# A change to a kernel

A Trainium2 kernel in Tile. Each change is traced through the code before it is run; then its result is given, and at the end why.

## The inputs

From the reference program:

~~~python
D_MODEL = 1024
BATCH = 1
SEQ = 1024
DEPTH = 1
DEC_BATCH = 1
DEC_SEQ = 1024
PAST_LEN = 128
N_META = 16
GRID_W = 64
HEAD_DIM = 64
N_Q_HEADS = 8
N_KV_HEADS = 2
ATTN_WIDTH = N_Q_HEADS * HEAD_DIM
KV_WIDTH = N_KV_HEADS * HEAD_DIM
LRU_WIDTH = D_MODEL - ATTN_WIDTH
LRU_BLOCKS = 8
LRU_BLOCK_W = LRU_WIDTH // LRU_BLOCKS
IN_WIDTH = ATTN_WIDTH + 2 * KV_WIDTH + 2 * LRU_WIDTH
CONV_W = 4
CONV_LEFT = 2
LRU_C = 8.0
ROPE_AXIS_DIM = HEAD_DIM // 2
ROPE_THETA = 10000.0
Q_BLOCK = 128
FFN_HIDDEN = -(-8 * D_MODEL // (3 * 256)) * 256
EPS = 1e-6
kernel_name = "hymba_griffin_axial_gqa_encoder"
_drawn_inputs = setup_inputs
def setup_inputs(seed: int = 0) -> dict:
    key = jax.random.key(seed)
    ks = jax.random.split(key, 24)
    f32 = jnp.float32
    nrm = lambda k, shape, scale: scale * jax.random.normal(k, shape, f32)
    gain = lambda k, shape: 1.0 + 0.02 * jax.random.normal(k, shape, f32)
    u = jax.random.uniform(ks[14], (DEPTH, 2, LRU_WIDTH), f32, minval=0.9, maxval=0.999)
    s = u ** (1.0 / LRU_C)
    lru_lam = jnp.log(s) - jnp.log1p(-s)
    return {
        "x_prompt": jax.random.normal(ks[0], (BATCH, SEQ, D_MODEL), f32),
        "x_sample": jax.random.normal(ks[1], (DEC_BATCH, DEC_SEQ, D_MODEL), f32),
        "meta_tokens": nrm(ks[2], (N_META, D_MODEL), 1.0),
        "norm_mix_g": gain(ks[3], (DEPTH, D_MODEL)),
        "w_in": nrm(ks[4], (DEPTH, D_MODEL, IN_WIDTH), D_MODEL ** -0.5),
        "q_norm_g": gain(ks[5], (DEPTH, HEAD_DIM)),
        "k_norm_g": gain(ks[6], (DEPTH, HEAD_DIM)),
        "conv_w": nrm(ks[7], (DEPTH, CONV_W, LRU_WIDTH), CONV_W ** -0.5),
        "conv_b": nrm(ks[8], (DEPTH, LRU_WIDTH), 0.01),
        "lru_w_a": nrm(ks[9], (DEPTH, 2, LRU_BLOCKS, LRU_BLOCK_W, LRU_BLOCK_W), LRU_BLOCK_W ** -0.5),
        "lru_b_a": nrm(ks[10], (DEPTH, 2, LRU_WIDTH), 0.01),
        "lru_w_x": nrm(ks[11], (DEPTH, 2, LRU_BLOCKS, LRU_BLOCK_W, LRU_BLOCK_W), LRU_BLOCK_W ** -0.5),
        "lru_b_x": nrm(ks[12], (DEPTH, 2, LRU_WIDTH), 0.01),
        "lru_lam": lru_lam,
        "attn_out_g": gain(ks[15], (DEPTH, ATTN_WIDTH)),
        "lru_out_g": gain(ks[16], (DEPTH, LRU_WIDTH)),
        "w_out": nrm(ks[17], (DEPTH, D_MODEL, D_MODEL), D_MODEL ** -0.5),
        "norm_ffn_g": gain(ks[18], (DEPTH, D_MODEL)),
        "w_gate_up": nrm(ks[19], (DEPTH, D_MODEL, 2 * FFN_HIDDEN), D_MODEL ** -0.5),
        "w_down": nrm(ks[20], (DEPTH, FFN_HIDDEN, D_MODEL), FFN_HIDDEN ** -0.5),
        "final_norm_g": gain(ks[21], (D_MODEL,)),
    }
def setup_inputs(seed=0):
    import zlib
    import numpy as np
    out = dict(_drawn_inputs(seed))
    spreads = {}
    factors = {'q_norm_g': 4.66,
     'k_norm_g': 4.675,
     'lru_b_a': 21.95,
     'lru_b_x': 8.0,
     'attn_out_g': 14.993,
     'lru_out_g': 15.025,
     'norm_ffn_g': 5.18,
     'final_norm_g': 7.489}
    for name, (base, spread) in spreads.items():
        noise = np.random.default_rng([zlib.crc32(name.encode()), seed]).standard_normal(out[name].shape)
        drawn = base * np.exp(spread * noise) if base else spread * noise
        out[name] = __import__('jax').numpy.asarray(drawn.astype(out[name].dtype))
    for name, factor in factors.items():
        out[name] = (out[name] * factor).astype(out[name].dtype)
    return out
~~~

## The kernel

This version passes the check below. Parts that the changes do not touch are left out, as marked.

~~~python
from contextlib import ExitStack
import concourse.bass as bass
import concourse.tile as tile
from concourse import mybir
from concourse._compat import with_exitstack
from concourse.masks import make_identity
F32 = mybir.dt.float32
F32R = mybir.dt.float32r
AF = mybir.ActivationFunctionType
ALU = mybir.AluOpType
AX = mybir.AxisListType
PSUM = bass.MemoryType.PSUM
P = 128
D = 1024
KD = D // P
NT = 1024
TT = NT // P
NM = 16
L = NT + NM
HD = 64
NH = 8
NKV = 2
LW = 512
CT = LW // P
# ... lines 25 to 39 left out
class Engine:
# ... lines 41 to 48 left out
    def __init__(self, eng, kind, plan):
        self.eng, self.kind, self.plan, self.free, self.sqrt = eng, kind, plan, 0.0, False
        self.cold, self.win, self.busy = True, 0, 0.0
    def clock(self, start, cost):
        while start >= (self.win + 1) * self.WINDOW:
# ... lines 54 to 59 left out
    def __getattr__(self, op):
        fn = getattr(self.eng, op)
        def emit(*args, **kw):
            plan = self.plan
# ... lines 64 to 68 left out
            ins = [a for a in aps if not any(a is o for o in aps[:1])]
            start = plan.ready(ins, outs)
            if op == "dma_start":
                start = max(start, plan.now, plan.dma)
                plan.dma = start + cols(out) * out.shape[0] * 4 / 340e3 + 0.1
                end = plan.end
                plan.done(ins, outs, plan.dma + 1.8)
                plan.end = end
                return fn(*args, **kw)
            if self.kind == "pe" and plan.depth == 0:
                plan.pace(max(start, self.free))
                start = plan.ready(ins, outs)
# ... lines 81 to 93 left out
            else:
                self.free = max(self.free, start, plan.now)
            self.free += cost
            plan.done(ins, outs, self.free + self.SYNC)
            if self.kind == "pe":
                plan.now = max(plan.now, self.free)
            return fn(*args, **kw)
        return emit
class Plan:
    LEAD = 0.3
    def __init__(self):
        self.now = self.end = self.dma = 0.0
        self.depth = 0
        self.tasks = []
        self.tiles = {}
        self.slots = {}
        self.last = {}
        self.bufs = {"rope_sm": 1, "_sm_": 4, "_ps_g_": 5, "_ps_d_": 3}
    @staticmethod
    def key(ap):
        dims = list(ap.ap)
        lo = ap.offset % dims[0][0] if dims[0][0] else ap.offset
        hi = lo + 1
        for st, n in dims[1:]:
            if st > 0:
                hi += st * (n - 1)
            else:
                lo += st * (n - 1)
        p0 = ap.offset // dims[0][0] if dims[0][0] else 0
        st, n = dims[1] if len(dims) > 2 else (0, 1)
        w = hi - lo - st * (n - 1)
        if not (w < st and n > 1):
            st, n, w = 0, 1, hi - lo
        return ap.tensor, (lo, hi, p0, p0 + dims[0][1], st, n, w)
# ... lines 128 to 135 left out
    def slot_free(self, tile):
        names = self.slots.get(tile.cap_key, ())
        n = next((n for tag, n in self.bufs.items() if tag in str(tile.cap_key)), 1)
        return self.last[names[-n]] if len(names) >= n else 0.0
    def ready(self, ins, outs):
        t = 0.0
        for aps, k in ((ins, 0), (outs, 1)):
            for ap in aps:
# ... lines 144 to 147 left out
                if d is None:
# ... lines 149 to 155 left out
    def done(self, ins, outs, end):
        self.end = max(self.end, end)
        for aps, k in ((ins, 1), (outs, 0)):
            for ap in aps:
# ... lines 160 to 162 left out
                if tile.name not in self.tiles:
                    self.slots.setdefault(tile.cap_key, []).append(tile.name)
# ... lines 165 to 167 left out
    def pace(self, start):
        while True:
            t = min((e[0] for e in self.tasks), default=1e9)
            if t > start:
                break
            self.now = max(self.now, t)
            self.tick()
    def spawn(self, g, wait=0.0):
        self.tasks.append([self.now + wait, g])
        return g
    def tick(self, us=0.0):
        self.now += us
        for e in list(self.tasks):
            if e[0] <= self.now + 1e-6:
                end, self.end = self.end, 0.0
                self.depth += 1
                try:
                    wait = next(e[1])
                    e[0] = max(self.now + 0.05, self.end - self.LEAD) if wait is None else self.now + wait
                except StopIteration:
                    self.tasks.remove(e)
                self.depth -= 1
# ... lines 190 to 199 stand in the diff
        while self.tasks:
            self.finish(*[e[1] for e in self.tasks])
@with_exitstack
def hymba_kernel(ctx, tc, ins, outs, dbg=None):
    nc = tc.nc
    plan = Plan()
    pe, act, dve, pool = (Engine(e, k, plan) for e, k in (
        (nc.tensor, "pe"), (nc.scalar, "act"), (nc.vector, "dve"), (nc.gpsimd, "pool")))
    sync = Engine(nc.sync, "sync", plan)
    spawn, tick, live, wait_for, finish, drain = (
        plan.spawn, plan.tick, plan.live, plan.wait_for, plan.finish, plan.drain)
    sb = ctx.enter_context(tc.tile_pool(name="sb", bufs=1))
    ctx.enter_context(tc.manual_schedule())
    def slot(tag, shape, dt=F32, name=None):
        return sb.tile(shape, dt, tag=tag, name=name or tag)
    def fv(ap):
        return ap.bitcast(F32)
    def dump(name, ap):
        if dbg is not None and name in dbg:
# ... lines 219 to 221 left out
    ones2 = sb.tile([P, 2], F32, name="ones2")
    dve.memset(ones2, 1.0)
    onec = ones2[:, 0:1]
    negh = sb.tile([P, TT], F32, name="negh")
    dve.memset(negh, -0.5)
    sm = ctx.enter_context(tc.tile_pool(name="sm", bufs=4))
    ropeC = {n: sb.tile([P, TT, HD], F32, name="ropeC" + n) for n in "qk"}
    ropeS = {n: sb.tile([P, TT, HD], F32, name="ropeS" + n) for n in "qk"}
    gk_b = sb.tile([P, HD], F32, name="gk_b")
    meta_lru = sb.tile([P, CT, NM], F32, name="meta_lru")
    convw = sb.tile([P, CT, 4], F32, name="convw")
    convb = sb.tile([P, CT], F32, name="convb")
    hb_a = sb.tile([P, 2, CT], F32, name="hb_a")
    hb_x = sb.tile([P, 2, CT], F32, name="hb_x")
    c2 = sb.tile([P, 2, CT], F32, name="c2")
    c2n = sb.tile([P, 2, CT], F32, name="c2n")
    c2d = sb.tile([P, 2, CT], F32, name="c2d")
    g_att = sb.tile([P, CT], F32, name="g_att")
    g_lru = sb.tile([P, CT], F32, name="g_lru")
# ... lines 241 to 244 left out
    def setup_rope(T_, arena):
# ... lines 246 to 251 left out
        rs = arena2[:, 512:1024].rearrange("p (t d) -> p t d", d=HD)
        sync.dma_start(out=rc, in_=ins["rope"][0].rearrange("(t p) d -> p t d", p=P))
        sync.dma_start(out=rs, in_=ins["rope"][1].rearrange("(t p) d -> p t d", p=P))
        yield 8.0
        for nm, g, scale in (("k", gk_b, 1.0), ("q", gq_b, 0.125)):
# ... lines 257 to 261 left out
            pool.tensor_tensor(ropeC[nm], rc, gs[:, None, :].to_broadcast([P, TT, HD]), ALU.mult)
            yield
            gv = gs.rearrange("p (a b c) -> p a b c", a=2, b=2)
            for a in range(2):
                for b in range(2):
                    c0 = a * 32 + b * 16
                    pool.tensor_tensor(
                        ropeS[nm][:, :, c0:c0 + 16],
                        rs[:, :, c0:c0 + 16],
                        gv[:, a, 1 - b, :][:, None, :].to_broadcast([P, TT, 16]),
# ... lines 272 to 274 left out
    def setup_lru(arena):
        with nc.allow_non_contiguous_dma(reason="small per-channel parameters"):
# ... lines 277 to 279 left out
            sync.dma_start(out=g_att, in_=ins["attn_out_g"][0].rearrange("(c p) -> p c", p=P))
# ... lines 281 to 289 left out
        ab, e, t, t2, acc, mx = (w(i) for i in range(6))
        dve.scalar_tensor_tensor(ab, lam, -1.0, lam, ALU.mult, ALU.max)
        act.activation(e, ab, AF.Exp, scale=-1.0)
        dve.tensor_scalar(t, e, 2.0, None, ALU.add)
        dve.reciprocal(t, t)
        dve.tensor_tensor(t, t, e, ALU.mult)
        dve.tensor_tensor(t2, t, t, ALU.mult)
        dve.memset(acc, 1.0 / 19.0)
        for k in range(8, -1, -1):
            dve.tensor_tensor(acc, acc, t2, ALU.mult)
            dve.tensor_scalar(acc, acc, 1.0 / (2 * k + 1), None, ALU.add)
# ... lines 301 to 303 left out
        dve.scalar_tensor_tensor(acc, acc, 2.0, mx, ALU.mult, ALU.add)
# ... lines 305 to 307 left out
    def rstd(src_ss, n, width, cols=1):
        ms = sm.tile([P, cols], F32, tag=f"ms{cols}", name="ms")
        pool.tensor_scalar(ms[:n], src_ss, 1.0 / width, EPS, ALU.mult, ALU.add)
        r = sm.tile([P, cols], F32, tag=f"rs{cols}", name="rs")
        pool.tensor_tensor(r[:n], ms[:n], negh[:n, :cols], ALU.pow)
        return r
    class WStream:
        def __init__(self, items, lo_eng, hi_dve=False):
# ... lines 316 to 319 left out
            self.raw = {}
            self.out = {}
            self.lo_eng = lo_eng
        def load(self):
# ... lines 324 to 327 left out
            raw = slot(f"wr{i % 2}", [P, 4, 256], name="wraw")
            for dst, src in self.items[i]:
                sync.dma_start(out=raw[:, :, dst], in_=src)
            self.raw[i] = raw
        def split(self, hi=None, lo=None):
# ... lines 333 to 336 left out
            raw = self.raw.pop(i)
            hi = slot(f"wh{i % 2}", [P, 4, 256], F32R, name="whi") if hi is None else hi
            lo = slot(f"wl{i % 2}", [P, 4, 256], F32R, name="wlo") if lo is None else lo
            if self.hi_dve and 4 <= i < 10:
                dve.tensor_copy(hi, raw)
            else:
                act.copy(hi, raw)
            self.lo_eng(i).tensor_tensor(lo, raw, fv(hi), ALU.subtract)
            self.out[i] = (hi, lo)
        def prime(self, n_split=1):
            self.load()
            self.load()
            for _ in range(n_split):
                self.split()
        def take(self, i, ahead=True):
            if ahead:
                while self.n_split < min(i + 2, len(self.items)):
                    self.split()
                    self.load()
            return self.out.pop(i)
    def wcols(w, kh, c0, n):
        return w[kh * 512:(kh + 1) * 512, c0:c0 + n].rearrange("(k p) c -> p k c", p=P)
    def mm3(out, lh, ll, rh, rl, first, last):
        pe.matmul(out, lhsT=lh, rhs=rh, start=first, stop=False)
        pe.matmul(out, lhsT=lh, rhs=rl, start=False, stop=False)
        pe.matmul(out, lhsT=ll, rhs=rh, start=False, stop=last)
    def chain(*gs):
        for g in gs:
            yield from g
    S_Q = [f"s{i}" for i in range(4)]
    S_Z = [f"s{i}" for i in range(4, 8)]
    S_K, S_C, S_CH, S_CL, S_XIN, S_GW, S_GR = (f"s{i}" for i in range(10, 17))
    w_in = ins["w_in"][0]
    w_out = ins["w_out"][0]
    def norm_task(src, dst, g_b, n):
        ss = sm.tile([P, 1], F32, tag="ss", name="ss")
        act.activation(dst[:n], src[:n], AF.Square, accum_out=ss[:n])
# ... lines 374 to 377 left out
    def trans_half(mk, xn, xs, c0, n, hf):
# ... lines 379 to 382 left out
        hi, lo = xs[hf][:, :, c0:c0 + n], xs[2 + hf][:, :, c0:c0 + n]
# ... lines 384 to 388 left out
        T.x = ins["x"][b]
        kv = [[(slice(0, 256), wcols(w_in, kh, 512, 256))] for kh in range(2)]
        items = []
        for ct in range(CT):
# ... lines 393 to 398 left out
        for c0 in (0, 256):
            for kh in range(2):
                items.append([(slice(0, 256), wcols(w_in, kh, c0, 256))])
        T.ws = WStream(items, lambda i: pool if i >= (4 if b else 2) else dve, True)
        T.xa, T.xb = (("XH0", "XL0"), ("XH1", "XL1"))[::1 if b == 0 else -1]
        T.xs = [None] * 4
        T.g = sm.tile([P, D], F32, tag="rope", name="gmix", bufs=1)
        T.xt = {}
        T.xn = {}
# ... lines 408 to 412 left out
        T.xt[t] = slot(XT_TAGS[t % 4], [P, D], name="xt")
        sync.dma_start(out=T.xt[t], in_=T.x[t * P:(t + 1) * P, :])
    def xnorm(T, t):
        T.xn[t] = slot(XN_TAGS[t % 4], [P, D], name="xn")
# ... lines 417 to 447 left out
    def p1(T, b):
        T.st = ExitStack()
        ps = T.ps = T.st.enter_context(tc.tile_pool(name="ps", bufs=1, space=PSUM))
        st = ExitStack()
        ps_a = st.enter_context(tc.tile_pool(name="ps_a", bufs=1, space=PSUM))
        T.tset, T.ti = (0, 1, 2), 0
        def bank(tag, shape, name):
            return (ps_a if tag[0] == "a" else ps).tile(shape, F32, tag=tag, name=name)
# ... lines 456 to 464 left out
        T.bank, T.bank_t = bank, bank_t
# ... lines 466 to 543 left out
        def kv_meta_post(kp):
# ... lines 545 to 548 left out
            tmp = slot(S_Q[3], [P, 512], name="ropem")[:NM, 0:256]
# ... lines 550 to 569 left out
        def q_mm(qc, wbase, order, ready):
            banks = []
            for kh in range(2):
                wh, wl = ws.take(wbase + kh)
                for t in range(TT):
# ... lines 575 to 580 left out
                    if t % 2 == 1 and kh == 1:
                        if not qtok:
                            wait_for(lambda: CT - 1 in live_g)
# ... lines 584 to 643 left out
        def conv_task(ct):
            xin, cs = xins[ct % 2], css[ct % 2]
# ... lines 646 to 653 left out
        def lru_task(ct):
# ... lines 655 to 665 left out
            cs = css[ct % 2]
# ... lines 667 to 698 left out
            mul = pool if ct < CT - 1 else dve
# ... lines 700 to 732 left out
        T.n_g = T.n_mm = T.n_kv = 0
        class LruMM:
# ... lines 735 to 739 left out
            def piece(self, ai, kh, evac=True):
                ct, lin = self.ct, ai < NPIN
                c0, c1 = self.cols(ai)
# ... lines 743 to 755 left out
            def evac(self, ai):
                ct, lin, o = self.ct, ai < NPIN, self.o[ai]
                c0, c1 = self.cols(ai)
# ... lines 759 to 761 left out
                if lin:
# ... lines 763 to 769 left out
                    if c1 == L:
                        lru_tasks.append(spawn(lru_task(ct)))
                else:
                    if ct not in z:
                        finish(*r0_tasks)
                        z[ct] = slot(S_Z[ct], [P, NT], name=f"z{ct}")
                    live_z.setdefault(ct, []).append(spawn(gelu_task(ct, o, c0 - NM)))
# ... lines 777 to 779 left out
            def rest(self, pins=range(NPIN)):
                for ais in (pins, range(NPIN, NPIN + 2)):
                    for kh in range(2):
                        for ai in ais:
                            self.piece(ai, kh)
                        if kh == 0 and ais is not pins:
# ... lines 786 to 791 left out
        def xm_task():
            xm = slot(S_C, [P, D], name="xm")
# ... lines 794 to 797 left out
            for hf in range(2):
                trans_half(bank_t, xmn, xs, 0, NM, hf)
        def split_task(bufs):
            for hi, lo in bufs:
                ws.split(hi, lo)
                ws.load()
                yield
        def kv_mm(t, tag, w, tmp):
            kp = bank(tag, [P, 1, 256], "qp0")
            for hf in range(2):
                tok_half(kp[:, 0], NM + t * P, P, *w[hf], hf, hf == 0, hf == 1)
                tick()
                yield
            r_tasks.append(spawn(kv_post(kp, t, 1, lambda n: (tmp[:, 0], tmp[:, 1]), [])))
        if b == 0:
            for hf in range(2):
                xs_alloc(T, hf)
            wx = slot("H", [P, 4, 4, 256], F32R, name="wx")
            xmn = slot(S_GR, [P, D], name="xmn")
            second = (wx[:, 0], wx[:, 1]), (wx[:, 2], wx[:, 3])
            xm = spawn(xm_task(), 9.0)
            early = spawn(split_task(second), 12.0)
            setup = slot(S_Z[3], [P, 1024], name="setup")
            rp, lr = spawn(setup_rope(T, setup)), spawn(setup_lru(setup), 20.0)
            nx = T.nx
            for t in range(TT + 1):
                if t + 2 < TT:
                    nx.append(spawn(xnorm(T, t + 2)))
                if t < TT:
                    finish(nx[t])
# ... lines 828 to 831 left out
                kv = kv_mm(t - 1, ("a2", "d0", "d1")[t % 3], first, ktmp[:, (t - 1) % 4]) if t else iter(())
                for hf in range(2):
                    if t < TT:
                        trans_half(bank_t, T.xn[t], xs, NM + t * P, P, hf)
                    tick()
                    next(kv, None)
                next(kv, None)
                if t == 4:
                    finish(early, xm)
# ... lines 841 to 847 left out
            mp = bank("t0", [NM, 256], "mp")
            for kh in range(2):
                tok_half(mp, 0, NM, *first[kh], kh, kh == 0, kh == 1)
            r_tasks.append(spawn(kv_meta_post(mp)))
        else:
            second = [tuple(slot(tag, [P, 4, 256], F32R, name="wkv") for tag in tags)
                      for tags in (("s6", "s7"), ("s3", "s5"))]
            early = spawn(split_task(second))
            mm0 = LruMM(0, first)
        mm0.rest(() if b == 0 else range(NPIN))
        if b == 1:
            finish(early)
            ktmp = sm.tile([P, 4, 2, P], F32, tag="rope", name="kropet", bufs=1)
            for t in range(TT):
                if t > 3:
                    finish(r_tasks[t - 4])
                for _ in kv_mm(t, ("a2", "a0", "a1", "d0")[t % 4], second, ktmp[:, t % 4]):
                    pass
        r0_tasks = list(r_tasks)
        T.n_kv = TT
        for ct in range(1, CT):
            LruMM(ct, (ws.take(2 + 2 * ct, False), ws.take(3 + 2 * ct, False))).rest()
        def z_task():
            while live(T.k_task):
                yield
            zw = T.zw = [slot(t, [P, CT, NT], F32R, name="zw") for t in T.xa]
            zs = T.zs = slot("wl0", [P, NT], name="zs")
            zq = slot("wh0", [P, NT], name="zq")
            for ct in range(CT):
                while live(lru_tasks[ct]):
                    yield
                act.mul(zw[0][:, ct], z[ct], g_lru[:, ct:ct + 1])
                act.activation(zs if ct == 0 else zq, z[ct], AF.Square)
                yield
                dve.scalar_tensor_tensor(zw[1][:, ct], z[ct], g_lru[:, ct:ct + 1], fv(zw[0][:, ct]),
                                         ALU.mult, ALU.subtract)
                if ct:
                    dve.tensor_tensor(zs, zs, zq, ALU.add)
                T.n_z = ct + 1
                yield
        def h_task():
            while live(T.k_task, *lru_tasks):
                yield
            T.h = slot("H", [P, TT, D], name="h")
            for t in range(TT):
                sync.dma_start(out=T.h[:, t, :], in_=T.x[t * P:(t + 1) * P, :])
        def k_prep():
            while T.n_g < CT:
                yield
            T.kh = kh_ = [slot(t, [P, L], F32R, name="kh") for t in (S_C, S_CH)]
            T.kl = kl_ = [slot(t, [P, L], F32R, name="kl") for t in (S_CL, S_GW)]
            tps = []
            for c0 in (0, 512, 1024):
                tp = bank(f"a{c0 // 512}", [P, 512], "ktp")
                tps.append(tp)
                if c0 < NT:
                    for i in range(4):
                        pe.transpose(tp[:, i * P:(i + 1) * P], ktok[:, c0 // P + i, :], idf)
# ... lines 906 to 909 left out
            for i, tp in enumerate(tps):
                cc = slice(i * 512, min(i * 512 + 512, L))
                n = cc.stop - cc.start
                for v in range(NKV):
                    same = slice(v * HD, (v + 1) * HD)
                    act.copy(kh_[v][same, cc], tp[same, :n])
                    parts.append((v, same, slice((1 - v) * HD, (2 - v) * HD), cc, tp[same, :n]))
            for v, same, other, cc, src in parts:
                dve.tensor_tensor(kl_[v][same, cc], src, fv(kh_[v][same, cc]), ALU.subtract)
                sync.dma_start(out=fv(kh_[v][other, cc]), in_=fv(kh_[v][same, cc]))
                sync.dma_start(out=fv(kl_[v][other, cc]), in_=fv(kl_[v][same, cc]))
        T.n_z = 0
        T.ropes = spawn(q_ropes())
        def ready(o):
            if o[0] == "t":
                wait_for(lambda: T.n_g == CT)
            if o[0] == "d":
                finish(*live_z[CT - 1][int(o[1]):int(o[1]) + 1])
        for _ in q_mm(0, 10, ("a0", "a1", "d0", "a2"), ready):
            pass
        T.q1 = q_mm(1, 12, ("d1", "t0", "t1", "d0"), ready)
        for kh, t in T.q1:
            if t == 0:
                T.k_task = spawn(k_prep())
                spawn(h_task())
            if t == TT - 1:
                break
        T.z_task = spawn(z_task())
        finish(T.k_task)
        st.close()
        T.r_done = r_done
        T.vst, T.qtok = vst, qtok
    def attention(T, b):
        vst, qtok, kh_, kl_ = T.vst, T.qtok, T.kh, T.kl
        bank, bank_t = T.bank, T.bank_t
# ... lines 945 to 952 stand in the diff
                w_h, w_l = wt(ct)
# ... lines 954 to 964 stand in the diff
            raw = slot(f"wr{ck % 2}", [P, CT, 256], name="wlraw")
            sync.dma_start(out=raw, in_=w_out[LW:, ck * 256:(ck + 1) * 256].rearrange("(k p) c -> p k c", p=P))
            return raw
        def wl_split(ck, raw):
            hi = slot(("wh1", "s7")[ck % 2], [P, CT, 256], F32R, name="wLh")
            lo = slot(("wl1", "wl0")[ck % 2], [P, CT, 256], F32R, name="wLl")
            act.copy(hi, raw)
            for ct in range(CT):
                yield
                pool.tensor_tensor(lo[:, ct], raw[:, ct], fv(hi[:, ct]), ALU.subtract)
            wl_t[ck] = (hi, lo)
        def out_l():
            raws = [wl_raw(0), wl_raw(1)]
            while live(T.z_task):
                yield
            sp = bank("t2", [P, TT, 2], "sp")
            for t in range(TT):
                pe.matmul(sp[:, t, :], lhsT=T.zs[:, t * P:(t + 1) * P], rhs=ones2, start=True, stop=True)
            ssl = sm.tile([P, TT], F32, tag="ssl", name="ssl")
            dve.tensor_copy(ssl, sp[:, :, 0])
            rl = rstd(ssl, P, LW, TT)
            def splits(cks):
                for ck in cks:
                    yield from wl_split(ck, raws.pop(0))
                    if ck < 2:
                        raws.append(wl_raw(ck + 2))
            spawn(splits((0, 1)))
            for ck in range(4):
                while ck not in wl_t:
                    yield
                yield
                hi, lo = wl_t[ck]
# ... lines 997 to 1029 stand in the diff
            wait_for(lambda: len(T.r_done.get((pr // 2, qb * 2), "")) > 2)
            tp = bank("t2", [P, 256], "qtp")
            for s in range(2):
                pe.transpose(tp[:, s * P:(s + 1) * P], qtok[qb][:, s, pr * P:(pr + 1) * P], idf)
            e, o = qs_t[:, pr % 2, 0, :], qs_t[:, pr % 2, 1, :]
            act.copy(e[0:64], tp[0:64])
            act.copy(o[64:128], tp[64:128])
            later.append(lambda: dve.tensor_tensor(e[64:128], tp[0:64], fv(e[0:64]), ALU.subtract))
            later.append(lambda: dve.tensor_tensor(o[0:64], tp[64:128], fv(o[64:128]), ALU.subtract))
        KC = [(0, 348), (347, 348), (694, 346)]
        p_t = {}
        nm_t = {}
        def scores(j):
            hh, s = (j // 2) % NH, j % 2
            v = hh // 4
            q = qs_t[:, (hh // 2) % 2, hh % 2, s * P:(s + 1) * P]
            for c, (k0, n) in enumerate(KC):
                pe.matmul(S[:, c, :n], lhsT=q, rhs=kh_[v][:, k0:k0 + n], start=True, stop=False)
                pe.matmul(S[:, c, :n], lhsT=q, rhs=kl_[v][:, k0:k0 + n], start=False, stop=True)
        def rowmax(j):
            m3 = sm.tile([P, 4], F32, tag="m3", name="m3")
# ... lines 1051 to 1054 left out
        def expo(j):
            wait_for(lambda: T.n_z >= min(j, 3))
            nm = nm_t.pop(j)[:, 3:4]
            pt = slot(p_tags[j % 4], [P, 3 * 347], name="pexp")
            ssum = sm.tile([P, 1], F32, tag="ssum", name="ssum")
            act.activation(pt.rearrange("p (a b) -> p a b", a=3), S[:, :, :347], AF.Exp, bias=nm, accum_out=ssum)
            p_t[j] = (pt, ssum)
        def normalise(j):
            pt, ssum = p_t[j]
            r = sm.tile([P, 1], F32, tag="rsum", name="rsum")
            dve.reciprocal(r, ssum)
            pool.tensor_tensor(pt[:, :L], pt[:, :L], r.to_broadcast([P, L]), ALU.mult)
        def p_trans(j, part):
            u = (j // 2) % 2
            pt = p_t[j][0]
            cols = slice((j % 2) * P, (j % 2 + 1) * P)
# ... lines 1071 to 1073 left out
                pe.transpose(tp[:, i, :], pt[:, k * P:(k + 1) * P], idf)
            ks = slice(part * 4, part * 4 + 4)
            hi, lo = pt_b[u][:, 0, ks, cols], pt_b[u][:, 1, ks, cols]
            act.copy(hi, tp)
            later.append(lambda: dve.tensor_tensor(lo, tp, fv(hi), ALU.subtract))
        def p_trans_meta(hd):
            u = hd % 2
            tp = bank("t2", [NM, 256], "ptmp")
            for s in range(2):
                pe.transpose(tp[:, s * P:(s + 1) * P], p_t.pop(2 * hd + s)[0][:, NT:L], idf)
            act.copy(pt_m[:, u, 0, :], tp)
            later.append(lambda: dve.tensor_tensor(pt_m[:, u, 1, :], tp, fv(pt_m[:, u, 0, :]), ALU.subtract))
        at_t = {}
        def pv(hd):
            qb, hh = hd // NH, hd % NH
# ... lines 1089 to 1095 stand in the diff
                    pe.matmul(o, lhsT=vst[:, k, v, :], rhs=pt_b[u][:, s, k, :], start=(k == 0 and s == 0), stop=False)
                if k == 3:
                    yield
            for s in range(2):
                pe.matmul(o, lhsT=vmeta[:, v, :], rhs=pt_m[:, u, s, :], start=False, stop=(s == 1))
            keep = slice((hh % 2) * HD, (hh % 2 + 1) * HD)
            other = slice((1 - hh % 2) * HD, (2 - hh % 2) * HD)
            dst = at_t[qb][keep, hh // 2, :]
            act.copy(dst, o[other])
# ... lines 1105 to 1151 stand in the diff
                yield
            g2 = sm.tile([P, D], F32, tag="rope", name="gffn", bufs=1)
            sync.dma_start(out=g2, in_=bcast_rows(ins["norm_ffn_g"][0]))
            yield 4.0
            for t in range(TT):
                while not X2_FREE[t]():
                    yield
                x2.append(slot(X2S[t], [P, D], name="x2n"))
# ... lines 1160 to 1166 stand in the diff
        def flush():
            for f in later:
                f()
            later.clear()
        flush()
        for j in range(-1, NSUB + 2):
            if 0 <= j < NSUB:
                normalise(j)
            if j + 1 < NSUB:
                scores(j + 1)
                rowmax(j + 1)
            flush()
            tick(TK)
            if j == 1:
                assert next(T.q1, None) is None
                pt_b.extend(slot(t, [P, 2, TT, 256], F32R, name="pt") for t in T.xb)
            if 0 <= j - 1 < NSUB:
                p_trans(j - 1, 0)
                flush()
            if j + 1 < NSUB:
                expo(j + 1)
            tick(TK)
            if j >= 3 and j % 2 == 1:
                pvs = pv((j - 3) // 2)
            next(pvs, None)
            if j < 1:
                for _ in range(4):
                    next(T.q1)
            elif not next(filler, None):
                next(filler, None)
            if 0 <= j - 1 < NSUB:
                p_trans(j - 1, 1)
                if j % 2 == 0:
                    p_trans_meta((j - 1) // 2)
            if (j + 3) % 4 == 0 and 4 <= j + 3 < NSUB:
                qs_prep((j + 3) // 16, ((j + 3) // 4) % 4)
            T.n_sub = j + 2
# ... lines 1204 to 1223 stand in the diff
        h = T.h
        out = outs[b]
        st = ExitStack()
        ps_g = st.enter_context(tc.tile_pool(name="ps_g", bufs=5, space=PSUM))
        ps_d = st.enter_context(tc.tile_pool(name="ps_d", bufs=3, space=PSUM))
        ws = T.ws2
        x2a = [slot(t, [P, 4, NT], F32R, name="x2" + t) for t in T.xa]
        xs = [T.x2s[0], x2a[0], T.x2s[1], x2a[1]]
        def x2t(hf, ts):
# ... lines 1233 to 1239 stand in the diff
            raw = slot((S_CH, S_CL)[t % 2], [P, D], name="wdraw")
            sync.dma_start(out=raw, in_=ins["w_down"][0, t * P:(t + 1) * P, :])
            if t % 3 == 1:
                both = slot("V", [P, 2, D], F32R, name="wdv")
                hi, lo = both[:, 0], both[:, 1]
            else:
                a_, b_ = ("s6", "s7") if t % 3 == 0 else (S_K, S_C)
                hi = slot(a_, [P, D], F32R, name="wdh")
                lo = slot(b_, [P, D], F32R, name="wdl")
# ... lines 1249 to 1255 stand in the diff
            for kh in range(2):
                wh, wl = ws.take(2 * t + kh)
                begin(kh)
# ... lines 1259 to 1269 stand in the diff
                        sg = slot(S_XIN if i == 1 else S_GW, [P, 2, 512], name="silu")
                        act.activation(sg[:, 0], g, AF.Tanh, scale=0.5)
                        dve.scalar_tensor_tensor(sg[:, 1], sg[:, 0], 1.0, g, ALU.add, ALU.mult)
                        dve.scalar_tensor_tensor(sg[:, 0], sg[:, 1], 0.5, u, ALU.mult, ALU.mult)
                        act.copy(ah[:, c0:c0 + 512], sg[:, 0])
                        dve.tensor_tensor(al[:, c0:c0 + 512], sg[:, 0], fv(ah[:, c0:c0 + 512]), ALU.subtract)
            act_t[t] = (ah, al)
        def down(ts, tmps=None):
            for t in range(TT):
                for hf in range(2):
                    op = ps_d.tile([P, 512], F32, tag="d", name="dn")
                    cs_ = slice(hf * 512, hf * 512 + 512)
                    for i, ht in enumerate(ts):
                        ah, al = act_t[ht]
                        wh, wl = wd_t[ht]
                        mm3(op, ah[:, t * P:(t + 1) * P], al[:, t * P:(t + 1) * P], wh[:, cs_], wl[:, cs_],
                            i == 0, i == len(ts) - 1)
                    if tmps is None or hf == 0:
                        dve.tensor_tensor(h[:, t, cs_], op, h[:, t, cs_], ALU.add)
                    else:
                        tmp = tmps[:, t % 2]
                        act.copy(tmp, op)
                        pool.tensor_tensor(h[:, t, cs_], tmp, h[:, t, cs_], ALU.add)
                    yield t, hf
        def final(t, junk):
            ss = sm.tile([P, 2], F32, tag="ssf", name="ssf")
            for hf in range(2):
                jk = mk_g([P, 512], "jk") if junk is None else junk[:, hf * 512:hf * 512 + 512]
                act.activation(jk, h[:, t, hf * 512:hf * 512 + 512], AF.Square, accum_out=ss[:, hf:hf + 1])
            yield
            pool.tensor_tensor(ss[:, 0:1], ss[:, 0:1], ss[:, 1:2], ALU.add)
            r = rstd(ss[:, 0:1], P, D)
            yield
# ... lines 1303 to 1315 stand in the diff
        gf_b = slot(S_GR, [P, D], name="gfin")
        sync.dma_start(out=gf_b, in_=bcast_rows(ins["final_norm_g"]))
        if nxt is None:
            groups = [[t, t + 1] for t in range(0, NHT - 4, 2)] + [[NHT - 4], [NHT - 3, NHT - 2, NHT - 1]]
        else:
            groups = [[t, t + 1] for t in range(0, NHT, 2)]
        mk_d = lambda sh, nm: ps_d.tile(sh, F32, tag="d", name=nm)
        mk_g = lambda sh, nm: ps_g.tile(sh, F32, tag="g", name=nm)
        nxt_gu = 2
        def begin(kh):
            if kh == 0:
                xload_all(nxt, (0, 2, 3))
                nxt.ws.load()
                xload_all(nxt, (4, 5, 1))
                nxt.ws.load()
                nxt.xdone = set()
                nxt.nx = [spawn(xnorm_all(nxt, ts, mk_d), w) for ts, w in (((0, 3, 5), 3.5), ((2, 4, 1), 5.0))]
            else:
                nxt.ws.split()
                xs_alloc(nxt, 0)
                nxt.tr = spawn(xtrans_all(nxt, 0, (0, 2, 3, 4, 5, 1), mk_d, 0.8))
        for i, g in enumerate(groups):
            while nxt_gu <= min(NHT - 1, g[-1] + 1):
                wd_load(nxt_gu)
                if nxt is not None and nxt_gu == NHT - 1:
                    p1_begin(nxt, b + 1)
                    sync.dma_start(out=nxt.g, in_=bcast_rows(ins["norm_mix_g"][0]))
                    gu(nxt_gu, begin=begin)
                else:
                    gu(nxt_gu)
                nxt_gu += 1
            if i + 1 < len(groups):
                for _ in down(g):
                    pass
        assert nxt_gu == NHT
        if nxt is not None:
# ... lines 1352 to 1356 left out
            def rest():
                spawn(xnorm_all(nxt, (6, 7), mk_g), 3.0)
                while live(nxt.tr):
                    yield
                yield from xtrans_all(nxt, 1, (0, 2, 3, 4, 5, 1), mk_g, 0.8)
                for hf in range(2):
                    yield from xtrans_all(nxt, hf, (6, 7), mk_g, 0.8)
            rest_t = spawn(rest())
            for _ in down(groups[-1]):
                tick()
            finish(rest_t)
            junk = slot("s2", [P, D], name="junk")
            def finals():
                for t in range(TT):
                    yield from final(t, junk)
            nxt.after = spawn(finals(), 1.0)
        else:
            for t, hf in down(groups[-1]):
                tick()
                if hf == 1:
                    spawn(final(t, None))
            drain()
        st.close()
    def ffn_stream(T):
        wgu = ins["w_gate_up"][0]
        items = []
        for t in range(NHT):
            for kh in range(2):
                items.append([
                    (slice(0, 128), wcols(wgu, kh, t * P, P)),
                    (slice(128, 256), wcols(wgu, kh, HID + t * P, P)),
                ])
        T.ws2 = WStream(items, lambda i: pool if i % 2 else dve)
# ... lines 1390 to 1393 left out
    for T in trunks:
        T.ffn_begin = lambda T=T: ffn_stream(T)
    T = trunks[0]
# ... lines 1397 to 1404 left out
    T.nx = []
    for t in range(2):
        T.nx.append(spawn(xnorm(T, t)))
        finish(T.nx[t])
# ... lines 1409 to 1414 left out
_INS = ['meta_tokens', 'norm_mix_g', 'w_in', 'q_norm_g', 'k_norm_g', 'conv_w', 'conv_b',
        'lru_w_a', 'lru_b_a', 'lru_w_x', 'lru_b_x', 'lru_lam', 'attn_out_g', 'lru_out_g', 'w_out',
# ... lines 1417 to 1426 left out
def build(inputs, dbg_shapes=None):
# ... lines 1428 to 1440 left out
    outs = [nc.dram_tensor(f"out_{i}", (1, NT, D), F32, kind="ExternalOutput").ap()[0] for i in range(2)]
# ... lines 1442 to 1445 left out
def kernel(**inputs):
# ... lines 1447 to 1449 left out
    return tuple(r.results[0][f"out_{i}"] for i in range(2))
~~~

## The check

Each version is built for the chip and then run in the instruction-level simulator with its race detector on. The run must end, and the outputs must be finite and agree with the reference within bounds. A version can fail by a data race, a semaphore race, a deadlock, NaN or inf, wrong values, a read of memory that it has not written, or a refusal by the build. The simulator fills memory that was never written with NaN and refuses most reads of bytes that still belong to an earlier tile. Tile gives a tile its slot at its first write; tiles of one tag take their slots in the order in which the code first writes them, while other ready work may be reordered; a deadlock over slots is found when the kernel is built.

## Change 1, to the kernel above

~~~diff
--- before.py
+++ after.py
@@ -190,10 +190,12 @@
                 self.end = max(self.end, end)
     def live(self, *gs):
         return any(e[1] is g for e in self.tasks for g in gs)
+    def idle(self):
+        self.now = max(self.now, min(e[0] for e in self.tasks))
+        self.tick()
     def wait_for(self, cond):
         while not cond():
-            self.now = max(self.now, min(e[0] for e in self.tasks))
-            self.tick()
+            self.idle()
     def finish(self, *gs):
         self.wait_for(lambda: not self.live(*gs))
     def drain(self):
@@ -945,8 +947,10 @@
         T.tset = (0, 1)
         S = T.st.enter_context(tc.tile_pool(name="ps_s", bufs=1, space=PSUM)).tile([P, 3, 512], F32, name="S")
         dve.memset(S[:, 2, 346:348], NEG)
-        def out_block(aw, wt, t, c0, n, r, tmp=None):
-            op = bank("d1", [P, 512], "op")[:, :n]
+        n_op = [0]
+        def out_block(aw, wt, t, c0, n, r):
+            n_op[0] += 1
+            op = bank("d0" if T.n_pv == 4 * NH and n_op[0] % 2 else "d1", [P, 512], "op")[:, :n]
             cs_ = slice(c0, c0 + n)
             for ct in range(CT):
                 a_h, a_l = aw(ct)
@@ -954,11 +958,7 @@
                 mm3(op, a_h, a_l, w_h, w_l, ct == 0, ct == CT - 1)
                 if ct < CT - 1 and (n == 512 or ct == 1):
                     yield
-            if tmp is None:
-                dve.scalar_tensor_tensor(T.h[:, t, cs_], op, r, T.h[:, t, cs_], ALU.mult, ALU.add)
-            else:
-                act.mul(tmp[:, c0 // 512], op, r)
-                pool.tensor_tensor(T.h[:, t, cs_], tmp[:, c0 // 512], T.h[:, t, cs_], ALU.add)
+            dve.scalar_tensor_tensor(T.h[:, t, cs_], op, r(), T.h[:, t, cs_], ALU.mult, ALU.add)
             yield True
         wl_t = {}
         def wl_raw(ck):
@@ -997,33 +997,38 @@
                 for t in range(TT):
                     yield from out_block(
                         lambda ct: (T.zw[0][:, ct, t * P:(t + 1) * P], T.zw[1][:, ct, t * P:(t + 1) * P]),
-                        lambda ct: (hi[:, ct, :], lo[:, ct, :]), t, ck * 256, 256, rl[:, t:t + 1])
+                        lambda ct: (hi[:, ct, :], lo[:, ct, :]), t, ck * 256, 256, lambda: rl[:, t:t + 1])
+                    T.n_l += 1
                 if ck < 2:
                     spawn(splits((ck + 2,)))
                 if ck == 2:
                     T.wa_task = spawn(wa_task())
-            T.l_done = True
         pt_b = []
         p_tags = [S_GR, "s4", "s5", "s6"]
         pt_m = slot(S_K, [NM, 2, 2, 256], F32R, name="ptm")
         qs_t = slot(S_XIN, [P, 2, 2, 256], F32R, name="qs")
-        wa = []
-        T.l_done = False
-        def wa_raw(ct):
-            raw = slot(f"wr{ct % 2}", [P, D], name="woraw")
-            sync.dma_start(out=raw, in_=w_out[ct * P:(ct + 1) * P, :])
+        T.n_l = T.n_wa = T.n_prep = T.n_pv = T.a_done = T.n_x2 = T.n_sub = 0
+        def wa_raw(i):
+            hf, pr = divmod(i, 2)
+            raw = slot(f"wr{pr}", [P, 2, 512], name="woraw")
+            sync.dma_start(out=raw, in_=w_out[pr * 256:pr * 256 + 256, hf * 512:hf * 512 + 512].rearrange(
+                "(k p) c -> p k c", p=P))
             return raw
         def wa_task():
             raws = [wa_raw(0), wa_raw(1)]
-            while not T.l_done:
-                yield
-            wa.extend(slot(t, [P, CT, D], F32R, name="wA") for t in T.xa)
-            for ct in range(CT):
-                act.copy(wa[0][:, ct], raws[ct])
-                (dve, pool)[ct % 2].tensor_tensor(wa[1][:, ct], raws[ct], fv(wa[0][:, ct]), ALU.subtract)
-                if ct + 2 < CT:
-                    raws.append(wa_raw(ct + 2))
-                yield 2.0
+            for i in range(4):
+                hf, pr = divmod(i, 2)
+                while T.n_l < (3 * TT + 4, 4 * TT)[hf]:
+                    yield
+                cs = slice(hf * 512, hf * 512 + 512)
+                act.copy(T.zw[0][:, 2 * pr:2 * pr + 2, cs], raws[i])
+                yield
+                for k, eng in enumerate((dve, pool)):
+                    eng.tensor_tensor(T.zw[1][:, 2 * pr + k, cs], raws[i][:, k], fv(T.zw[0][:, 2 * pr + k, cs]), ALU.subtract)
+                if i < 2:
+                    raws.append(wa_raw(i + 2))
+                yield
+                T.n_wa = i + 1
         NSUB = 4 * NH * 2
         later = []
         def qs_prep(qb, pr):
@@ -1089,7 +1094,7 @@
             u = hd % 2
             v = hh // 4
             if hh == 0:
-                at_t[qb] = slot(("wh0", "s0", "s1", "wh0")[qb], [P, CT, 256], name="attnT")
+                at_t[qb] = slot(("wh0", "s0", "s1", "s2")[qb], [P, CT, 256], name="attnT")
             o = bank("d0", [P, 256], "pvo")
             for k in range(TT):
                 for s in range(2):
@@ -1105,47 +1110,57 @@
             dve.tensor_tensor(dst, o[keep], dst, ALU.add)
             T.n_pv = hd + 1
             yield
+        a_t = {}
+        def a_prep():
+            for qb in range(4):
+                for ct in range(CT):
+                    while T.n_pv < qb * NH + 2 * ct + 2 or T.a_done < qb or T.n_l < 3 * TT:
+                        yield
+                    at = at_t[qb]
+                    if ct == 0:
+                        a_t[qb] = tuple(slot(t, [P, CT, 256], F32R, name=t + "a") for t in ("wh1", "wl1"))
+                    ah, al = a_t[qb]
+                    act.mul(ah[:, ct], at[:, ct], g_att[:, ct:ct + 1])
+                    yield
+                    dve.scalar_tensor_tensor(al[:, ct], at[:, ct], g_att[:, ct:ct + 1], fv(ah[:, ct]), ALU.mult, ALU.subtract)
+                    yield
+                    act.activation(at[:, ct], at[:, ct], AF.Square)
+                    yield
+                    if ct:
+                        pool.tensor_tensor(at[:, 0], at[:, 0], at[:, ct], ALU.add)
+                        yield
+                    T.n_prep += 1
         def out_a(qb):
-            at = at_t.pop(qb)
-            ah = slot("wh1", [P, CT, 256], F32R, name="ah")
-            al = slot("wl1", [P, CT, 256], F32R, name="al")
-            asq = slot("wl0", [P, CT, 256], name="asq")
-            act.activation(asq, at, AF.Square)
-            for ct in range(CT):
-                act.mul(ah[:, ct], at[:, ct], g_att[:, ct:ct + 1])
-                dve.scalar_tensor_tensor(al[:, ct], at[:, ct], g_att[:, ct:ct + 1], fv(ah[:, ct]), ALU.mult, ALU.subtract)
-            T.a_begun = qb + 1
-            pool.tensor_tensor(asq[:, 0:2], asq[:, 0:2], asq[:, 2:4], ALU.add)
-            pool.tensor_tensor(asq[:, 0], asq[:, 0], asq[:, 1], ALU.add)
-            oat = slot("s7", [P, 2, 512], name="oat") if qb < 3 else None
-            yield
-            yield
-            sp = bank("t2", [P, 2, 2], "spa")
-            for s in range(2):
-                pe.matmul(sp[:, s, :], lhsT=asq[:, 0, s * P:(s + 1) * P], rhs=ones2, start=True, stop=True)
-            ssa = sm.tile([P, 2], F32, tag="ssa", name="ssa")
-            dve.tensor_copy(ssa, sp[:, :, 0])
-            ra = rstd(ssa, P, LW, 2)
-            for s in range(2):
-                for hf in range(2):
+            ah, al = a_t[qb]
+            rs = []
+            def ra(s):
+                if not rs:
+                    sp = bank("t2", [P, 2, 2], "spa")
+                    for i in range(2):
+                        pe.matmul(sp[:, i, :], lhsT=at_t[qb][:, 0, i * P:(i + 1) * P], rhs=ones2, start=True, stop=True)
+                    ssa = sm.tile([P, 2], F32, tag="ssa", name="ssa")
+                    dve.tensor_copy(ssa, sp[:, :, 0])
+                    rs.append(rstd(ssa, P, LW, 2))
+                return rs[0][:, s:s + 1]
+            for hf in range(2):
+                while T.n_wa < 2 * hf + 2:
+                    yield False
+                for s in range(2):
                     yield from out_block(
                         lambda ct: (ah[:, ct, s * P:(s + 1) * P], al[:, ct, s * P:(s + 1) * P]),
-                        lambda ct: (wa[0][:, ct, hf * 512:hf * 512 + 512], wa[1][:, ct, hf * 512:hf * 512 + 512]),
-                        qb * 2 + s, hf * 512, 512, ra[:, s:s + 1], oat)
+                        lambda ct: tuple(w[:, ct, hf * 512:hf * 512 + 512] for w in T.zw),
+                        qb * 2 + s, hf * 512, 512, lambda: ra(s))
             T.a_done = qb + 1
-        T.n_pv = T.a_begun = T.a_done = T.n_x2 = T.n_sub = 0
         def fill():
             yield from out_l()
-            while len(wa) == 0 or live(T.wa_task):
-                yield
             for qb in range(4):
-                while T.n_pv < (qb + 1) * NH:
-                    yield
+                while T.n_prep < (qb + 1) * CT:
+                    yield False
                 yield from out_a(qb)
         x2 = T.x2 = []
-        X2S = ["s2", "s0", "s1", "s3", S_C, S_GW, S_XIN, S_GR]
-        X2_FREE = [lambda: T.a_done > 0, lambda: T.a_begun > 1, lambda: T.a_done > 1 and T.a_begun > 2,
-                   lambda: T.a_done > 1 and T.n_sub > 60] + [lambda: T.a_done > 2 and T.n_sub >= NSUB] * 2 + \
+        X2S = ["s7", "s0", "s3", "s1", S_C, S_GR, S_XIN, S_GW]
+        X2_FREE = [lambda: T.a_done > 0, lambda: T.a_done > 1, lambda: T.a_done > 1 and T.n_sub > 60,
+                   lambda: T.a_done > 2] + [lambda: T.a_done > 2 and T.n_sub >= NSUB] * 2 + \
                   [lambda: T.a_done > 3] * 2
         def x2norm():
             while T.a_done < 1 or live(T.ropes):
@@ -1160,7 +1175,13 @@
                 yield from norm_task(T.h[:, t, :], x2[t], g2, P)
                 T.n_x2 = t + 1
                 yield
+        def ffn_start():
+            while T.a_done < 3:
+                yield
+            T.ffn_begin()
+        ffn_t = spawn(ffn_start())
         spawn(x2norm())
+        spawn(a_prep())
         filler = fill()
         pvs = iter(())
         qs_prep(0, 0)
@@ -1204,20 +1225,18 @@
             tick(TK)
         for _ in pvs:
             pass
-        while T.a_begun < 4:
-            next(filler)
-        for _ in range(2):
-            next(filler)
-        T.ffn_begin()
         xs = T.x2s = [slot(t, [P, 4, NT], F32R, name="x2" + t) for t in T.xb]
         early = []
-        for _ in filler:
+        for step in filler:
+            if step is False:
+                plan.idle()
             tick()
-            while len(early) < min(T.n_x2, 4):
+            while len(early) < T.n_x2:
                 t = len(early)
                 trans_half(bank_t, x2[t], [xs[0], None, xs[1]], t * P, P, 0)
                 early.append(t)
         T.n_early = len(early)
+        finish(ffn_t)
         dump(f"h1{b}", T.h)
         T.st.close()
     def ffn(T, b, nxt):
@@ -1233,7 +1252,9 @@
             for t in ts:
                 wait_for(lambda: T.n_x2 > t)
                 trans_half(lambda sh, nm: ps_d.tile(sh, F32, tag="d", name=nm), T.x2[t], xs, t * P, P, hf)
-                yield
+                done[hf].add(t)
+                yield
+        done = [set(range(T.n_early)), set()]
         act_t = {}
         wd_t = {}
         def wd_load(t):
@@ -1249,7 +1270,7 @@
             act.copy(hi, raw)
             pool.tensor_tensor(lo, raw, fv(hi), ALU.subtract)
             wd_t[t] = (hi, lo)
-        def gu(t, side=iter(()), begin=lambda kh: None):
+        def gu(t, side=None, begin=lambda kh: None):
             accs = [ps_g.tile([P, 512], F32, tag="g", name="gu") for _ in range(4)]
             ah = slot(f"s{2 * (t % 3)}", [P, NT], F32R, name="acth")
             al = slot(f"s{2 * (t % 3) + 1}", [P, NT], F32R, name="actl")
@@ -1259,11 +1280,13 @@
                 for i in range(4):
                     w0 = (i % 2) * P
                     c0 = (i // 2) * 512
+                    while side and not done[kh] >= set(range(c0 // P, c0 // P + 4)):
+                        next(side)
                     for k in range(4):
                         kk = kh * 4 + k
                         mm3(accs[i], wh[:, k, w0:w0 + P], wl[:, k, w0:w0 + P],
                             xs[kh][:, k, c0:c0 + 512], xs[2 + kh][:, k, c0:c0 + 512], kk == 0, kk == KD - 1)
-                        if k % 2:
+                        if side and k % 2:
                             next(side, None)
                     if kh == 1 and i % 2 == 1:
                         g, u = accs[i - 1], accs[i]
@@ -1303,13 +1326,10 @@
             dve.scalar_tensor_tensor(h[:, t, :], h[:, t, :], r, gf_b, ALU.mult, ALU.mult)
             sync.dma_start(out=out[t * P:(t + 1) * P, :], in_=h[:, t, :])
             yield
-        for _ in x2t(0, range(T.n_early, 4)):
+        side = chain(x2t(0, range(T.n_early, 4)), x2t(1, range(4)), x2t(0, range(max(4, T.n_early), 8)), x2t(1, range(4, 8)))
+        gu(0, side)
+        for _ in side:
             pass
-        side = chain(x2t(0, range(4, 8)), x2t(1, range(8)))
-        for _ in range(2):
-            next(side)
-        gu(0, side)
-        assert next(side, None) is None
         wd_load(0)
         wd_load(1)
         gu(1)
~~~

### Trace

**Step 1. The diff, hunk by hunk.**
- `Plan.idle` is factored out of `wait_for`.
- `out_block` loses `tmp`, takes `r` as a callable, and uses PSUM tag `d0` or `d1`.
- `out_l` counts `T.n_l`.
- `wa_task` drops its own tiles and writes the attention half of `w_out` into `T.zw`. Raw tiles are `[P, 2, 512]` on `wr0`/`wr1`.
- `at_t[3]` moves from `wh0` to `s2`.
- `a_prep` is a new task that fills `wh1`/`wl1` and squares `at` in place. `out_a` shrinks.
- `X2S`/`X2_FREE` are reassigned, and `ffn_start` is spawned.
- The tail loop of `attention` idles on `False` and transposes up to 6 x2 tiles early, and `ffn` takes the rest.
- `ffn` gains `done`, and `gu(0, side)` pulls the transposes that it needs.

**Step 2. Does overwriting `T.zw` destroy data that `out_l` still needs?** `zw` is `[P, CT, NT]`, so columns are tokens for `out_l` and output columns for `out_a`. For i = 0 and 1, hf = 0: the wait is `T.n_l < 28`, and the write covers columns 0..511, which are tokens 0..3. `T.n_l += 1` follows each block, so at 28 the blocks ck = 0..2 and ck = 3, t = 0..3 are emitted. The remaining blocks t = 4..7 read columns 512..1023. For i = 2 and 3, hf = 1, the wait is for 32, when no reader is left. It is one tile, so Tile orders each write after the emitted reads of those bytes. The guard `(3 * TT + 4, 4 * TT)[hf]` closes this.

**Step 3. Are the weights laid out right?** i = 0..3 gives (hf, pr) = (0,0), (0,1), (1,0), (1,1). The raw tile takes rows pr·256..+256 and columns hf·512..+512, as p, k, c. It lands in `zw[0][:, 2pr:2pr+2, cs]`; the low part goes to `2 * pr + k`. So chunk ct holds rows ct·128, and `w[:, ct, hf*512:...]` reads exactly that. Each hf needs n_wa of 2 and then 4, and `while T.n_wa < 2 * hf + 2` asks for just that. A raw tile is 2·512·4 = 4096 bytes, the same as `[P, 4, 256]`. `wa_raw(2)` reuses `wr0` only after both subtractions of `raws[0]` are emitted.

**Step 4. Does `a_prep` read finished chunks?** Head hh writes chunk hh//2. For qb = 0, ct = 0 it waits for n_pv ≥ 2, heads 0 and 1; for qb = 3, ct = 3 for n_pv ≥ 32. `T.n_pv = hd + 1` follows the add into `dst`. Per chunk the order is scaled high part, low part, then Square in place; both scaled reads precede the overwrite, and Tile tracks the reuse. The pool adds gather chunks 1..3 into `at[:, 0]`. `n_prep` reaches 4(qb+1) after the last add, and `fill` waits for that before `ra` reads `at_t[qb][:, 0]`.

**Step 5. Are `wh1`/`wl1` free when `a_t` takes them?** They held wL for ck = 0 and 2. Allocation needs n_l ≥ 24, so ck = 2 is fully emitted; ck = 3 uses `s7`/`wl0`. For later qb, `T.a_done < qb` holds allocation until the previous `out_a` ends. There is no circular wait: prep(qb) needs a_done ≥ qb, and out_a(qb) needs prep(qb).

**Step 6. Is `s2` free for `at_t[3]`?** pv(24) starts at j = 51. If `qtok` occupies the `S_Q` tags in order, qtok[2] was last transposed at j + 3 = 44. The allocation of `qtok` is among the left-out lines. The old code put x2[0] in `s2` under only a_done > 0, which fits that reading. The old holder of `wh0` at the end is gone: `at_t[0]` finishes at a_done = 1.

**Step 7. PSUM.** The `d0` choice needs `T.n_pv == 32`, set after the last read of `pvo`. The tile `[P, 512]` fp32 is 2 KiB, one bank. Blocks run one after another, and each `op` is read by the vector engine before the tag returns. The Trainium skill's PSUM page allows a VectorE instruction one PSUM tensor input; here `op` is that one, with `r()` and `T.h` in SBUF. For `t2` in `ra`: could a deferred `later` read of `t2` still be pending? `flush()` runs after `p_trans(j - 1, 0)` and the filler comes before `p_trans_meta` and `qs_prep`, so `later` is empty there. After the loop, j = 65 has flushed everything.

**Step 8. x2 slots.** x2[0] in `s7` follows ck = 3. x2[1] in `s0` waits for a_done > 1, past at_t[1]. x2[2] in `s3` waits for n_sub > 60, past the last `qs_prep` at j = 57. x2[3] in `s1` waits for a_done > 2, past at_t[2]. x2[5] in `S_GR` waits for n_sub ≥ 64, set at j = 62 after `p_trans_meta(30)` read p_t[60]. x2[7] in `S_GW` waits for a_done = 4. The h rows match: t = 2, 3 need a_done > 1; t = 4, 5 need > 2; t = 6, 7 need > 3.

**Step 9. `ffn_start`.** It fires at a_done ≥ 3. By then n_wa = 4, so `wr0`/`wr1` are done, and `wh0`/`wl0` have no readers to come. The body of the priming call is left out. The old code called it while `ah`/`al` still lived in `wh1`/`wl1` with reads to follow, so a second split there is not indicated.

**Step 10. `gu(0, side)`: could the first writes into `s0`, `s1`, `S_XIN`, `S_GW` precede a pending transpose of x2[1], x2[3], x2[6] or x2[7]?** That could deadlock, so count. With n_early = 4, kh = 0: i = 0 pulls two, (1,0) and (1,1). i = 1 pulls (1,2) and (1,3). i = 2 must first pull (0,4)..(0,7), then two: (1,4), (1,5). i = 3 pulls (1,6), (1,7). At kh = 1 nothing remains. With n_early = 6, i = 2 forces (0,6), (0,7) and the rest is equal; with 8 nothing is forced; with 2, i = 0 forces (0,2), (0,3) first. Every case is finished before kh = 1, where `sg`, `ah` and `al` are first written. `done[hf].add(t)` precedes the yield, so the forced loop cannot meet an exhausted generator.

**Step 11. The remaining `gu(0)` reuse and the waits.** `x2a` takes over the `zw` tags after out_a(3) is emitted. `T.x2s` takes `T.xb` after all `pv`. `ws.take(0)` splits into `wh1` after a_t[3]'s last read. `wd_load(0)` uses `s6`/`s7` after the sides are drained. `idle` takes `min` over tasks: on `False`, `a_prep` or `wa_task` is still queued, so it is not empty. `out_l` yields `None` while waiting, but takes about one block per j, so its 32 blocks end well before j = 65.

**Step 12. Weighing.** No fault was met. The riskiest new access is the weight write into `T.zw` under running `out_l` matmuls, closed by `while T.n_l < (3 * TT + 4, 4 * TT)[hf]`; next is the slot reuse in `gu(0)`, closed by the count in step 10. Residual doubt rests on left-out lines for `qtok` and the priming call. The forecast is that the check is passed.

Verdict before the run: it passes the check (chance of passing: 86 in 100).

### Result

The version passed the check.

## Why change 1 passed

A near version deadlocked:

~~~text
DeadlockException: Deadlock detected!
Tile woraw_4679 (needed by I-4680, InstDMACopy from kernel.py::77) is waiting for a slot of tag 'wr0' of pool 'sb' (bufs=1); all of that tag's slots are held by woraw_4331.
Tile attnT_4385 (needed by I-4450, InstTensorCopy from kernel.py::100) is waiting for a slot of tag 'wh0' of pool 'sb' (bufs=1); all of that tag's slots are held by attnT_2433.
Tile pvo_4509 (needed by I-4510, InstMatmult from kernel.py::100) is waiting for a slot of tag 'd0' of pool 'ps' (bufs=1); all of that tag's slots are held by pvo_4386.
If the tiles on a line above must be live at the same time, raise bufs= for their tag or give some of them another tag.
[cut]
~~~

From that version to this one:

~~~diff
--- before.py
+++ after.py
@@ -1095,5 +1095,5 @@
             v = hh // 4
             if hh == 0:
-                at_t[qb] = slot(("wh0", "s0")[qb % 2], [P, CT, 256], name="attnT")
+                at_t[qb] = slot(("wh0", "s0", "s1", "s2")[qb], [P, CT, 256], name="attnT")
             o = bank("d0", [P, 256], "pvo")
             for k in range(TT):
@@ -1159,7 +1159,7 @@
                 yield from out_a(qb)
         x2 = T.x2 = []
-        X2S = ["s1", "s7", "s2", "s3", S_C, S_GR, S_XIN, S_GW]
-        X2_FREE = [lambda: T.a_done > 0, lambda: T.a_done > 0, lambda: T.a_done > 1 and T.n_sub > 46,
-                   lambda: T.a_done > 1 and T.n_sub > 60] + [lambda: T.a_done > 2 and T.n_sub >= NSUB] * 2 + \
+        X2S = ["s7", "s0", "s3", "s1", S_C, S_GR, S_XIN, S_GW]
+        X2_FREE = [lambda: T.a_done > 0, lambda: T.a_done > 1, lambda: T.a_done > 1 and T.n_sub > 60,
+                   lambda: T.a_done > 2] + [lambda: T.a_done > 2 and T.n_sub >= NSUB] * 2 + \
                   [lambda: T.a_done > 3] * 2
         def x2norm():
~~~

The easiest place to break was the attention tile. pv(16) starts at j = 35 and first writes `at_t[2]` with `act.copy(dst, o[other])`. By then `out_a(0)` may not have begun, since `fill` runs `out_l` first, and its `spa` matmuls read `at_t[0]` only after that and after `while T.n_wa < 2 * hf + 2`.

The near version used `("wh0", "s0")[qb % 2]`, so `at_t[2]` needed the slot of `at_t[0]`. Its message shows attnT_4385 waiting for `wh0`, held by attnT_2433. pvo_4509 waits for `d0`, held by pvo_4386, which likely cannot be released because I-4450, the copy out of it, is stuck. The matmuls that would release attnT_2433 are likely written behind pvo_4509 on the tensor queue. woraw_4679 waits for `wr0` because the `act.copy` that reads woraw_4331 likely stands behind I-4450. The message names the three slots, not the queue links.

The passing line `("wh0", "s0", "s1", "s2")[qb]` gives each query block its own tag, so no attention tile waits for another. The new `X2S` moves x2 off `s1` and `s2`: only x2[3] returns to `s1`, under `T.a_done > 2`, when every read of `at_t[2]` has been emitted. The rule comes from the message and Tile's slot order.

The trace in hindsight. The forecast was right. Steps 6 and 8 decide it: `at_t[3]` in `s2` from j = 51 after the transpose at j + 3 = 44, and each x2 slot behind its `a_done` guard. They are thin where the near version failed: step 6 never asks about `at_t[2]` at pv(16), j = 35, and step 5's "no circular wait" covers task conditions, not instructions queued on one engine. The count in step 10 holds: eight pulls at kh = 0, plus the forced ones, end the transposes before `s0` and `s1` are rewritten. Step 6 rested on the left-out `qtok` lines and step 9 on the left-out priming call; the pass settles both for the build and the simulator. The chip was not run.

To carry over. When a consumer is made to wait for later-loaded weights, check whether any tile it still has to read shares a tag with a tile that a producer writes earlier in program order, and follow that wait through the engines' queues as well as the task conditions.
